# A change to a kernel

A Trainium2 kernel in raw Bass. Each change is traced through the code before it is run; then its result is given, and at the end why.

## The inputs

From the reference program:

~~~python
D_MODEL = 1024
BATCH = 1
SEQ = 256
DEPTH = 2
GRID_W = 64
N_MEM = 256
HEAD_DIM = 64
N_MIXERS = 4
MIXER_WIDTH = D_MODEL // N_MIXERS
MIXER_HEADS = MIXER_WIDTH // HEAD_DIM
D_MIX = N_MIXERS * MIXER_WIDTH
NA_KH_MAX = 8
NA_KW = 16
NA_QCB = 16
NA_KCB = 32
RET_CHUNK = 128
ROPE_BASE = 10000.0
POOL_WINDOWS = (2, 4, 8, 16)
POOL_GROUP = MIXER_WIDTH // 4
GDN_CHUNK = 64
CONV_K = 4
MEM_HEADS = 4
MEM_HEAD_DIM = D_MODEL // MEM_HEADS
N_GROUPS = 4
EXPERTS_PER_GROUP = 8
N_EXPERTS = N_GROUPS * EXPERTS_PER_GROUP
TOP_K = 2
D_EXPERT = D_MODEL // 2
MOE_BLOCK = 128
EPS = 1e-6
F32 = jnp.float32
IN_SPLITS = (3 * MIXER_WIDTH, 7 * MIXER_WIDTH, 8 * MIXER_WIDTH, 12 * MIXER_WIDTH)
P_IN = 12 * MIXER_WIDTH + 4 * MIXER_HEADS
kernel_name = 'hybrid_parallel_heads_encoder'
_drawn_inputs = setup_inputs
def setup_inputs(seed: int = 0) -> dict:
    key = jax.random.key(seed)
    k = jax.random.split(key, 28)
    L, D, W, H = DEPTH, D_MODEL, MIXER_WIDTH, MIXER_HEADS
    def nrm(i, shape, scale):
        return jax.random.normal(k[i], shape, F32) * scale
    def gain(i, shape):
        return 1.0 + 0.05 * jax.random.normal(k[i], shape, F32)
    dt = jnp.exp(jax.random.uniform(k[10], (L, 2, H), F32, math.log(1e-3), math.log(1e-1)))
    return {
        'x': nrm(0, (BATCH, SEQ, D), 1.0),
        'mem': nrm(1, (BATCH, N_MEM, D), 1.0),
        'mix_norm_g': gain(2, (L, D)),
        'w_in': nrm(3, (L, D, P_IN), D ** -0.5),
        'na_rpb': nrm(4, (L, H, 2 * NA_KH_MAX - 1, 2 * NA_KW - 1), 0.1),
        'ret_norm_g': gain(5, (L, W)),
        'pool_w': nrm(6, (L, len(POOL_WINDOWS), POOL_GROUP, POOL_GROUP), POOL_GROUP ** -0.5),
        'pool_scale': gain(7, (L, W)),
        'gdn_conv_w': nrm(8, (L, CONV_K, 3 * W), CONV_K ** -0.5),
        'gdn_a_log': jnp.log(jax.random.uniform(k[9], (L, 2, H), F32, 1.0, 16.0)),
        'gdn_dt_bias': dt + jnp.log(-jnp.expm1(-dt)),
        'gdn_norm_g': gain(11, (L, HEAD_DIM)),
        'w_out': nrm(12, (L, D_MIX, D), D_MIX ** -0.5),
        'mem_q_norm_g': gain(13, (L, D)),
        'mem_kv_norm_g': gain(14, (L, D)),
        'mem_w_q': nrm(15, (L, D, D), D ** -0.5),
        'mem_w_k': nrm(16, (L, D, D), D ** -0.5),
        'mem_w_v': nrm(17, (L, D, D), D ** -0.5),
        'mem_w_o': nrm(18, (L, D, D), D ** -0.5),
        'ffn_norm_g': gain(19, (L, D)),
        'w_group': nrm(20, (L, D, N_GROUPS), D ** -0.5),
        'b_group': nrm(21, (L, N_GROUPS), 0.01),
        'w_router': nrm(22, (L, D, N_EXPERTS), D ** -0.5),
        'b_router': nrm(23, (L, N_EXPERTS), 0.01),
        'w_gate': nrm(24, (L, N_EXPERTS, D, D_EXPERT), D ** -0.5),
        'w_up': nrm(25, (L, N_EXPERTS, D, D_EXPERT), D ** -0.5),
        'w_down': nrm(26, (L, N_EXPERTS, D_EXPERT, D), D_EXPERT ** -0.5),
        'final_norm_g': gain(27, (D,)),
    }
def setup_inputs(seed=0):
    import zlib
    import numpy as np
    out = dict(_drawn_inputs(seed))
    spreads = {}
    factors = {'na_rpb': 3.076, 'mem_q_norm_g': 2.876, 'b_group': 8.0, 'b_router': 3.359}
    for name, (base, spread) in spreads.items():
        noise = np.random.default_rng([zlib.crc32(name.encode()), seed]).standard_normal(out[name].shape)
        drawn = base * np.exp(spread * noise) if base else spread * noise
        out[name] = jnp.asarray(drawn.astype(out[name].dtype))
    for name, factor in factors.items():
        out[name] = (out[name] * factor).astype(out[name].dtype)
    return out
~~~

## The kernel

This version passes the check below. Parts that the changes do not touch are left out, as marked.

~~~python
from contextlib import ExitStack
import numpy as np
import concourse.bass as bass
from concourse import mybir
F32 = mybir.dt.float32
I32 = mybir.dt.int32
U32 = mybir.dt.uint32
ALU = mybir.AluOpType
ACT = mybir.ActivationFunctionType
AX = mybir.AxisListType.X
P = 128
D = 1024
T = 256
TT = T // P
DC = D // P
DEPTH = 2
GRID_W = 64
ROWS = T // GRID_W
HD = 64
NH = 4
W = NH * HD
RPB_H, RPB_W = 15, 31
NE = 32
EPG = 8
NG = 4
DE = 512
CHUNK = 64
LEVELS = 6
QUAD = 4
SLOTS = 32
NQ = NE // QUAD
NSLOT = 4
ESLOT = 6
P_IN = 12 * W + 4 * NH
EPS = 1e-6
POOL_WINDOWS = (2, 4, 8, 16)
NEG = -1e30
PV_A, PQ_B, PK_B, PV_B, PG_B, PU_C, PG_D, PAB = 0, 256, 512, 768, 1024, 1280, 1536, 1792
PW = PAB + 4 * NH
CONSTS = {}
# ... lines 41 to 46 left out
NCONST = _at
def constant_tables():
    c = np.zeros((P, NCONST), np.float32)
    def put(name, value):
        at, width = CONSTS[name]
        c[:, at:at + width] = np.asarray(value, np.float32).reshape(P, width)
# ... lines 53 to 70 left out
    inv = np.float32(10000.0) ** (-np.arange(HD // 2, dtype=np.float32) / np.float32(HD // 2))
# ... lines 72 to 83 left out
    decay = np.stack([np.where(diff >= 0, np.exp(lg[h] * np.maximum(diff, 0)),
                               np.exp(lg[::-1][h] * np.maximum(-diff, 0))) for h in range(NH)]) * HD ** -0.5
# ... lines 86 to 93 left out
def encoder(nc, a, out, taps):
    ctx = ExitStack()
    with ctx:
        sb = lambda name, shape, dt=F32: ctx.enter_context(nc.sbuf_tensor(name, shape, dt))
        def wide(ap, n):
            return ap.rearrange("p (k o) -> p k o", o=1).to_broadcast([ap.shape[0], ap.shape[1], n])
        def again(ap, n):
            return ap.rearrange("p (o k) -> p o k", o=1).to_broadcast([ap.shape[0], n, ap.shape[1]])
# ... lines 102 to 104 left out
        xnT = sb("xnT", [P, DC, T])
        rpb = sb("rpb", [P, 2048])
        m1, m2, m3, m4 = (sb(f"m{k}", [P, 2048]) for k in (1, 2, 3, 4))
# ... lines 108 to 132 left out
        def c(name):
            at, width = CONSTS[name]
            return const[:, at:at + width]
        ident, anti, ones, blocks, before = c("ident"), c("anti"), c("ones"), c("blocks"), c("before")
# ... lines 137 to 145 left out
        bias = rpb[:, :].rearrange("p (t h k) -> p t h k", t=TT, h=NH)
        rot1 = m4[:, 0:1024].rearrange("p (t k) -> p t k", t=TT)
        rot2 = m4[:, 1024:2048].rearrange("p (t k) -> p t k", t=TT)
        bqkT = m3[:, 0:1024].rearrange("p (c t) -> p c t", c=4)
        retS = xn[:, :, :].rearrange("p t (u k) -> p (t u) k", k=512)
        ret_o = m4[:, 0:512]
        ret_s = m4[:, 512:1024]
        diffT = m3[0:HD, 1024:2048].rearrange("p (g t) -> p g t", g=4)
        units = lambda m: m.rearrange("p (u k) -> p u k", k=P)
        decay, lT, inv, invT = (units(m[:, :]) for m in (m1, m2, m3, m4))
        low = units(xn[:, :, :].rearrange("p t k -> p (t k)"))
        prod = units(rpb[:, :])
        qkv = conv_in[:, :, :].rearrange("p c t -> p (c t)")[:, 0:TT * 768].rearrange("p (t k) -> p t k", t=TT)
        qkT = xnT
        wT = m2[:, 0:1024].rearrange("p (d t f k) -> p d t f k", d=2, t=TT, f=2)
        qdT = m2[:, 1024:2048].rearrange("p (d t f k) -> p d t f k", d=2, t=TT, f=2)
        uval = m3[:, 0:1024].rearrange("p (u k) -> p u k", k=HD)
        decays = tables[:, 0:2048].rearrange("p (h k) -> p h k", h=NH)
        pools = tables[:, 2048:4096].rearrange("p (g s t) -> p g s t", g=4, s=TT)
        vbeta, kdec, kstate, qdec = (tables[:, 1024 * k:1024 * (k + 1)].rearrange("p (u k) -> p u k", k=HD) for k in range(4))
        xnf = xn[:, :, :].rearrange("p t k -> p (t k)")
        gdn_o = xnf[:, 1024:2048]
        state = small[:, 0:256].rearrange("p (d f e) -> p d f e", d=2, f=2)
        vnew = small[:, 256:512].rearrange("p (a f e) -> p a f e", a=2, f=2)
# ... lines 170 to 193 left out
        bank = [ctx.enter_context(nc.psum_tensor(f"bank{k}", [P, 512], F32)) for k in range(8)]
        sem = lambda name: ctx.enter_context(nc.semaphore(name))
# ... lines 196 to 201 left out
        mixer_sems = []
        def lsem(name):
            s = sem(name)
            mixer_sems.append(s)
            return s
        def esem(name):
            s = sem(name)
            layer_sems.append(s)
            return s
# ... lines 211 to 214 left out
        tables_in = lsem("tables_in")
        vec_full, vec_evac, act_full, act_evac = lsem("vec_full"), lsem("vec_evac"), lsem("act_full"), lsem("act_evac")
        vec_step, act_step, pool_step = lsem("vec_step"), lsem("act_step"), lsem("pool_step")
        squares, means, rstds, normed = lsem("squares"), lsem("means"), lsem("rstds"), lsem("normed")
        maxed, exped, probs_ready = lsem("maxed"), lsem("exped"), lsem("probs_ready")
        rotated, ret_silu, ret_var, ret_rstd, ret_done = lsem("rotated"), lsem("ret_silu"), lsem("ret_var"), lsem("ret_rstd"), lsem("ret_done")
        conved, conv_silu, qk_sums, qk_rstd, qk_ready = lsem("conved"), lsem("conv_silu"), lsem("qk_sums"), lsem("qk_rstd"), lsem("qk_ready")
        gate_in, gate_exp, gate_in2, gate_ln, g_ready = lsem("gate_in"), lsem("gate_exp"), lsem("gate_in2"), lsem("gate_ln"), lsem("g_ready")
        gdiff, gexp, dec_exp, dec_masked, low_ready = lsem("gdiff"), lsem("gexp"), lsem("dec_exp"), lsem("dec_masked"), lsem("low_ready")
        lT_ready, inv0_ready, scaled, vnew_ready = lsem("lT_ready"), lsem("inv0_ready"), lsem("scaled"), lsem("vnew_ready")
        state_ready, gdn_var, gdn_rstd, gdn_silu, gdn_done = lsem("state_ready"), lsem("gdn_var"), lsem("gdn_rstd"), lsem("gdn_silu"), lsem("gdn_done")
        r_max, r_exp, ind_ready, np_ready = lsem("r_max"), lsem("r_exp"), lsem("ind_ready"), lsem("np_ready")
        sel_built, sel_turned, selwT_ready, x_added = esem("sel_built"), esem("sel_turned"), esem("selwT_ready"), esem("x_added")
        gathered, xg_ready = [esem(f"gathered{k}") for k in range(2)], [esem(f"xg_ready{k}") for k in range(2)]
        gate_full, up_full, silu_ready, hid_ready = esem("gate_full"), esem("up_full"), esem("silu_ready"), esem("hid_ready")
        hid_turned, hidT_ready, y_full = esem("hid_turned"), esem("hidT_ready"), [esem(f"y_full{k}") for k in range(2)]
        y_ready, scattered = [esem(f"y_ready{k}") for k in range(2)], [esem(f"scattered{k}") for k in range(4)]
        units_free = esem("units_free")
        layer_done, quad_ready = esem("layer_done"), esem("quad_ready")
        ranks_moved = esem("ranks_moved")
        PRE_UNITS = 16
        slot = lambda n: n % NSLOT
        U_DQK, U_DVG, U_TOK, U_AQK, U_MK, U_MV, U_OUT, U_MQ, U_MO = 0, 1, 2, 5, 6, 8, 10, 12, 14
        last_reader = {}
        done = {}
        filled = {}
# ... lines 241 to 244 left out
        def _(pe):
            pe.wait_ge(const_in, 16)
            pe.wait_ge(preset, 2)
            with pe.Fori(0, DEPTH) as l:
# ... lines 249 to 251 left out
                def fill(r):
                    n = count[r]
                    if n >= 4:
                        pe.wait_ge(evac[r], n - 3)
                    return bank[(0 if r == "v" else 4) + n % 4]
                def end(r, mm, name=None, units=()):
                    mm.then_inc(full[r], 1)
                    count[r] += 1
                    if name:
                        done[name] = (evac[r], count[r])
                        filled[name] = (full[r], count[r])
                    for u in units:
                        last_reader[u] = (full[r], count[r])
                def need(name):
                    pe.wait_ge(*done[name])
                def unit(n):
                    if n < NSLOT:
                        pe.wait_ge(first_in[n], 16 * l + 16)
                    else:
                        pe.wait_ge(unit_in[slot(n)], 16 * (n // NSLOT))
                def turn_x(name, src, k):
                    pe.wait_ge(normed, 2 * (k + 1))
                    for t in range(TT):
                        for g in range(2):
                            b = fill("v")
                            for q in range(4):
                                mm = pe.transpose(b[:, q * P:(q + 1) * P], src[:, t, (4 * g + q) * P:(4 * g + q + 1) * P], ident)
                            end("v", mm, name)
                def feature_major(n, f, rhsT, r, name):
                    w = ring3(n, 512)
                    b = fill(r)
                    for q in range(2):
                        for ch in range(DC):
                            mm = pe.matmul(b[:, q * T:(q + 1) * T], w[:, ch, (f + q) * P:(f + q + 1) * P], rhsT[:, ch, :],
                                           start=ch == 0, stop=ch == DC - 1)
                    end(r, mm, name, (n,))
                def token_major(n, t, lhsT, r, name):
                    w = ring3(n, 512)
                    b = fill(r)
                    for ch in range(DC):
                        mm = pe.matmul(b[:, :], lhsT[:, ch, t * P:(t + 1) * P], w[:, ch, :], start=ch == 0, stop=ch == DC - 1)
                    end(r, mm, name, (n,))
                def memory_keys(n, f):
                    need("memT")
                    unit(U_MK + n)
                    feature_major(U_MK + n, f, memT, "a", "memK")
                def memory_values(n, t):
                    unit(U_MV + n)
                    token_major(U_MV + n, t, memT, "a", "memV")
                def turn_probs(k):
                    for h in range(NH):
                        pe.wait_ge(probs_ready, NH * k + h + 1)
                        b = fill("a")
                        for kc in range(2):
                            for t in range(TT):
                                mm = pe.transpose(b[:, (2 * kc + t) * P:(2 * kc + t + 1) * P], prob[:, h, t, kc * P:(kc + 1) * P], ident)
                        end("a", mm, f"probT{k}{h}")
# ... lines 309 to 455 left out
                    for t in range(TT):
                        mm = pe.transpose(b[:, f * T + t * P:f * T + (t + 1) * P], ret_o[:, t * W + f * P:t * W + (f + 1) * P], ident)
                end("v", mm, "yB")
                memory_keys(1, 0)
                for q in range(4):
                    pe.wait_ge(inv0_ready, q + 1)
                    b = fill("a")
                    for k in range(4):
                        mm = pe.transpose(b[:, k * P:(k + 1) * P], invT[:, 4 * q + k, :], ident)
                    end("a", mm, f"inv{q}")
                    done[f"inv0{q}"] = done[f"inv{q}"]
                for n in range(1, LEVELS):
                    pe.wait_ge(low_ready, 2 * n)
                    for q in range(4):
                        need(f"inv{q}")
                        b = fill("a")
                        for k in range(4):
                            u = 4 * q + k
                            mm = pe.matmul(b[:, k * P:(k + 1) * P], low[:, u, :], inv[:, u, :], start=True, stop=True)
                        end("a", mm, f"prod{q}")
                        if q == 3:
                            filled[f"low_used{n}"] = filled["prod3"]
                    for q in range(4):
                        need(f"prod{q}")
                        if n > 1:
                            need(f"invT{q}")
                        if n < LEVELS - 1:
                            b = fill("v")
                            for k in range(4):
                                u = 4 * q + k
                                mm = pe.matmul(b[:, k * P:(k + 1) * P], invT[:, u, :], prod[:, u, :], start=True, stop=True)
                            end("v", mm, f"inv{q}")
                        b = fill("v")
                        for k in range(4):
                            u = 4 * q + k
                            mm = pe.matmul(b[:, k * P:(k + 1) * P], prod[:, u, :], invT[:, u, :], start=True, stop=True)
                        end("v", mm, f"invT{q}")
                pe.wait_ge(scaled, 4)
                for d in range(2):
                    b = fill("a")
                    for t in range(TT):
                        for f in range(2):
                            u0 = (2 * d + t) * NH + 2 * f
                            mm = pe.transpose(b[:, (2 * t + f) * P:(2 * t + f + 1) * P],
                                              qdec[:, u0:u0 + 2, :].rearrange("p u k -> p (u k)"), ident)
                    end("a", mm, "qdT")
                need("invT3")
                for d in range(2):
                    b = fill("a")
                    for k in range(8):
                        u = 8 * d + k
                        mm = pe.matmul(b[:, k * HD:(k + 1) * HD], invT[:, u, :], vbeta[:, u, :], start=True, stop=True)
                    end("a", mm, "uval")
                for d in range(2):
                    b = fill("a")
                    for par in range(2):
# ... lines 512 to 518 left out
                for s in range(4):
                    where = [(d, (s if d == 0 else 3 - s) // 2, (s if d == 0 else 3 - s) % 2) for d in range(2)]
                    if s:
# ... lines 522 to 530 left out
                        for par in range(2):
# ... lines 532 to 537 left out
                            end("a", mm, f"gdn_q{s}")
                    pe.wait_ge(vnew_ready, 4 * (s + 1))
                    if s < 3:
                        for d, t, hf in where:
# ... lines 542 to 624 left out
                    def unit(n):
                        pe.wait_ge(expert_in[n % ESLOT], 16 * (n // ESLOT + 1) + 16 * (12 // ESLOT) * use)
                        return ring[:, n % ESLOT, :].rearrange("p (e k) -> p e k", e=QUAD)
# ... lines 628 to 679 left out
        def _(v):
# ... lines 681 to 686 left out
            with v.Fori(0, DEPTH) as l:
                n_own = [0]
                n_in = [0]
                def own(ins):
                    n_own[0] += 1
                    ins.then_inc(vec_step, 1)
                    v.wait_ge(vec_step, n_own[0])
                def take():
                    v.wait_ge(vec_full, n_in[0] + 1)
                    return bank[n_in[0] % 4]
                def taken(ins):
                    n_in[0] += 1
                    ins.then_inc(vec_evac, 1)
                    v.wait_ge(vec_evac, n_in[0])
                def norm(src, dst, k):
                    v.wait_ge(squares, 2 * (k + 1))
                    v.tensor_scalar(ss[:, k, 2:4], ss[:, k, 0:2], 1.0 / D, EPS, ALU.mult, ALU.add).then_inc(means, 1)
                    v.wait_ge(rstds, k + 1)
                    for t in range(TT):
                        v.tensor_scalar(dst[:, t, :], src[:, t, :], rstd[:, k, t:t + 1], None, ALU.mult).then_inc(normed, 1)
                def take_turned(dstT, k):
                    for t in range(TT):
                        for g in range(2):
                            b = take()
                            taken(v.tensor_tensor(dstT[:, 4 * g:4 * g + 4, t * P:(t + 1) * P], b[:, :].rearrange("p (c k) -> p c k", c=4),
                                                  wide(gains[:, k, 4 * g:4 * g + 4], P), ALU.mult))
                mx = dsm[:, 240:248].rearrange("p (h t) -> p h t", t=TT)
                def scores(mask):
                    for h in range(NH):
                        b = take()
                        bv = b[:, :].rearrange("p (t k) -> p t k", t=TT)
                        if mask:
                            taken(v.tensor_tensor(prob[:, h], bv, again(c("band"), TT), ALU.add))
                        else:
                            taken(v.tensor_copy(prob[:, h], bv))
                        own(v.tensor_reduce(mx[:, h, :], prob[:, h], AX, ALU.max))
                        v.tensor_scalar(mx[:, h, :], mx[:, h, :], -1.0, None, ALU.mult).then_inc(maxed, 1)
                def weights(k):
                    for h in range(NH):
                        v.wait_ge(exped, 2 * (NH * k + h + 1))
                        own(v.reciprocal(stat[:, 2 * h:2 * h + 2], stat2[:, 2 * h:2 * h + 2]))
                        v.tensor_tensor(prob[:, h], prob[:, h], wide(stat[:, 2 * h:2 * h + 2], T), ALU.mult).then_inc(probs_ready, 1)
# ... lines 729 to 739 left out
                for k in range(4):
                    for ch in range(6):
# ... lines 742 to 746 left out
                        if k < 3:
                            n_own[0] += 1
                            ins.then_inc(vec_step, 1)
                        else:
                            ins.then_inc(conved, 1)
                        if k < 3 and ch == 5:
                            v.wait_ge(vec_step, n_own[0])
                for t in range(TT):
                    v.wait_ge(*done[f"gate{t}"])
                ab = projv[:, :, PAB:PAB + 16]
                t16 = lambda k: dcol(k).rearrange("p (t u) -> p t u", t=TT)
# ... lines 758 to 774 left out
                for n in range(2):
                    v.wait_ge(*done[f"tok{n}0"])
                for t in range(TT):
                    src = projv[:, t, PQ_B:PQ_B + 512].rearrange("p (h k) -> p h k", k=HD)
# ... lines 779 to 806 left out
                weights(0)
                v.wait_ge(*filled["probT03"])
                gc4 = unit_col(GC)
                for d in range(2):
# ... lines 811 to 822 left out
                taken(v.tensor_copy(ret_o, b[:, :]))
                o3 = ret_o.rearrange("p (u k) -> p u k", k=HD)
                s3 = ret_s.rearrange("p (u k) -> p u k", k=HD)
                own(v.tensor_reduce(stat[:, 0:8], o3, AX, ALU.add))
                own(v.tensor_scalar(stat[:, 0:8], stat[:, 0:8], 1.0 / HD, None, ALU.mult))
                own(v.tensor_tensor(o3, o3, wide(stat[:, 0:8], HD), ALU.subtract))
                own(v.tensor_tensor(s3, o3, o3, ALU.mult))
                own(v.tensor_reduce(stat[:, 0:8], s3, AX, ALU.add))
                v.tensor_scalar(stat[:, 8:16], stat[:, 0:8], 1.0 / HD, EPS, ALU.mult, ALU.add).then_inc(ret_var, 1)
                v.wait_ge(dec_masked, 4)
                v.wait_ge(*filled["probT03"])
                for par in range(2):
                    b = take()
                    for d in range(2):
                        u0 = (2 * d + par) * 4
                        ins = v.tensor_tensor(lT[:, u0:u0 + 4, :], b[:, :].rearrange("p (u k) -> p u k", u=4), decay[:, u0:u0 + 4, :], ALU.mult)
                    taken(ins)
                for par in range(2):
                    b = take()
# ... lines 842 to 857 left out
                for q in range(4):
                    d = q // 2
                    o = invT[:, 4 * q:4 * q + 4, :]
                    own(v.tensor_tensor(o, lT[:, 4 * q:4 * q + 4, :], again(level[:, 0, d, :], 4), ALU.mult))
                    v.tensor_tensor(o, again(ident, 4), o, ALU.subtract).then_inc(inv0_ready, 1)
                b4, e4, s4 = unit_col(BETA), unit_col(EGC), unit_col(ESL)
                be4 = unit_col(T0)
                def scale_rows(dst, w, col):
                    for d in range(2):
                        for par in range(2):
                            for t in range(TT):
                                u0 = ((2 * d + par) * TT + t) * 2
                                v4 = qkv[:, t, :].rearrange("p (w f a k) -> p w a f k", w=3, f=2, a=2)
                                ins = v.tensor_tensor(dst[:, u0:u0 + 2, :], v4[:, w, par], wide(col[:, t, d, par::2], HD), ALU.mult)
                    ins.then_inc(scaled, 1)
                for n in range(1, LEVELS):
                    for q in range(4):
                        for m in ((inv, invT) if n < LEVELS - 1 else (invT,)):
                            if n == 1 and m is inv:
                                v.wait_ge(*done[f"inv0{q}"])
                            b = take()
                            o = m[:, 4 * q:4 * q + 4, :]
                            taken(v.tensor_tensor(o, o, b[:, :].rearrange("p (u k) -> p u k", u=4), ALU.subtract))
                    if n == 1:
                        v.wait_ge(gexp, 3)
                        v.wait_ge(*filled["diffT"])
                        own(v.tensor_tensor(dcol(T0), dcol(BETA), dcol(EGC), ALU.mult))
                        scale_rows(vbeta, 2, b4)
                    if n == 2:
                        scale_rows(kdec, 1, be4)
                    if n == 3:
                        scale_rows(kstate, 1, s4)
                        for d in range(2):
                            for t in range(TT):
                                ins = v.tensor_tensor(qdec[:, (2 * d + t) * NH:(2 * d + t + 1) * NH, :], qkv[:, t, 0:W].rearrange("p (h k) -> p h k", h=NH),
                                                      wide(e4[:, t, d, :], HD), ALU.mult)
                        ins.then_inc(scaled, 1)
                v.wait_ge(*done["uval"])
                ov = gdn_o.rearrange("p (d t f a e) -> p d t a f e", d=2, t=TT, f=2, a=2)
                u6 = uval.rearrange("p (d a t f) e -> p d a t f e", d=2, a=2, t=TT)
                for s in range(4):
                    where = [(d, (s if d == 0 else 3 - s) // 2, (s if d == 0 else 3 - s) % 2) for d in range(2)]
                    for par in range(2):
                        if s:
                            b = take()
                        for d, t, hf in where:
                            r = slice(hf * HD, (hf + 1) * HD)
                            if s:
                                v.tensor_tensor(vnew[r, par], u6[r, d, par, t], b[r, 0:P].rearrange("p (f e) -> p f e", f=2), ALU.subtract).then_inc(vnew_ready, 1)
                            else:
                                v.tensor_copy(vnew[r, par], u6[r, d, par, t]).then_inc(vnew_ready, 1)
                        if s:
                            taken(v.tensor_copy(stat2[:, 0:1], b[:, 0:1]))
# ... lines 911 to 922 left out
                    if s:
                        v.wait_ge(*done[f"gdn_q{s}"])
                    b = take()
                    for d, t, hf in where:
# ... lines 927 to 946 left out
                def add_to_x():
                    for n in range(2):
                        for t in range(TT):
                            b = take()
                            o = x[:, t, n * 512:(n + 1) * 512]
                            taken(v.tensor_tensor(o, o, b[:, :], ALU.add))
# ... lines 953 to 1054 left out
        def _(s):
            s.wait_ge(x_in, 16)
            with s.Fori(0, DEPTH) as l:
                n_in = [0]
                def take():
                    s.wait_ge(act_full, n_in[0] + 1)
                    return bank[4 + n_in[0] % 4]
                def taken(ins):
                    n_in[0] += 1
                    ins.then_inc(act_evac, 1)
                def squares_of(src, junk, k):
                    for t in range(TT):
                        s.activation(junk[:, t, :], src[:, t, :], ACT.Square, accum_out=ss[:, k, t:t + 1]).then_inc(squares, 1)
                def exps(k):
                    for h in range(NH):
                        s.wait_ge(maxed, NH * k + h + 1)
                        for t in range(TT):
                            s.activation(prob[:, h, t, :], prob[:, h, t, :], ACT.Exp, bias=dsm[:, 240 + 2 * h + t:241 + 2 * h + t],
                                         accum_out=stat2[:, 2 * h + t:2 * h + t + 1]).then_inc(exped, 1)
                def memory_keys(n, f):
                    b = take()
                    taken(s.copy(memK[:, 4 * n + f:4 * n + f + 2, :], b[:, :].rearrange("p (c t) -> p c t", c=2)))
                def memory_values(n, t):
                    b = take()
                    taken(s.copy(memV[:, t, n * 512:(n + 1) * 512], b[:, :]))
# ... lines 1080 to 1087 left out
                for ch in range(6):
                    s.wait_ge(conved, ch + 1)
                    s.activation(convT[:, ch, :], convT[:, ch, :], ACT.Silu).then_inc(conv_silu, 1)
                s.wait_ge(*done["gate1"])
                s.activation(projv[:, :, PG_D:PG_D + W], projv[:, :, PG_D:PG_D + W], ACT.Silu).then_inc(gdn_silu, 1)
                s.wait_ge(gate_in, 1)
# ... lines 1094 to 1099 left out
                for n in range(1, 3):
                    b = take()
                    taken(s.copy(projv[:, 0, n * 512:(n + 1) * 512], b[:, :]))
                s.wait_ge(*done["tok21"])
                s.wait_ge(*done["tok20"])
                s.activation(projv[:, :, PG_B:PG_B + W], projv[:, :, PG_B:PG_B + W], ACT.Silu).then_inc(ret_silu, 1)
                b = take()
# ... lines 1107 to 1116 left out
                s.activation(dcol(ESL), dcol(T0), ACT.Exp).then_inc(gexp, 1)
                s.wait_ge(*done["gc"])
                s.activation(egl, egl, ACT.Exp).then_inc(gexp, 1)
                for h in range(NH):
# ... lines 1121 to 1127 left out
                for q in range(4):
                    s.wait_ge(vec_evac, done["gc"][1] + q + 1)
                    o = decay[:, 4 * q:4 * q + 4, :]
                    s.activation(o, o, ACT.Exp).then_inc(dec_exp, 1)
                memory_keys(0, 2)
                for f in range(2):
                    b = take()
                    taken(s.copy(diffT[:, 2 * f:2 * f + 2, :], b[0:HD, :].rearrange("p (c t) -> p c t", c=2)))
                memory_keys(1, 0)
                for q in range(4):
                    b = take()
                    taken(s.copy(inv[:, 4 * q:4 * q + 4, :], b[:, :].rearrange("p (u k) -> p u k", u=4)))
                for n in range(1, LEVELS):
                    for q in range(4):
                        b = take()
                        taken(s.copy(prod[:, 4 * q:4 * q + 4, :], b[:, :].rearrange("p (u k) -> p u k", u=4)))
                for d in range(2):
                    b = take()
                    taken(s.copy(qdT[:, d].rearrange("p t f k -> p (t f) k"), b[:, :].rearrange("p (u k) -> p u k", u=4)))
                for d in range(2):
                    b = take()
                    taken(s.copy(uval[:, 8 * d:8 * d + 8, :], b[:, :].rearrange("p (u k) -> p u k", u=8)))
                for d in range(2):
                    b = take()
                    taken(s.copy(wT[:, d].rearrange("p t f k -> p (t f) k"), b[:, :].rearrange("p (u k) -> p u k", u=4)))
# ... lines 1153 to 1164 left out
                memory_values(1, 1)
                s.wait_ge(*done["x_mix1"])
                squares_of(x, xn, 2)
                for n in range(2):
# ... lines 1169 to 1175 left out
                for h in range(NH):
                    b = take()
                    taken(s.copy(attT[:, 2 * h:2 * h + 2, :], b[:, :].rearrange("p (c t) -> p c t", c=2)))
                s.wait_ge(*done["x_mem1"])
                squares_of(x, xn, 3)
                s.wait_ge(r_max, 1)
# ... lines 1182 to 1185 left out
                def expert_pass(it):
                    s.wait_ge(sel_turned, it)
                    s.copy(selwT, bank[2][:, 0:T].rearrange("p (t k) -> p t k", t=TT)).then_inc(selwT_ready, 1)
                    s.wait_ge(gate_full, it)
                    s.activation(silu_g, bank[3][:, :], ACT.Silu).then_inc(silu_ready, 1)
                    s.wait_ge(hid_turned, it)
                    s.copy(hidT, bank[5][:, :].rearrange("p (c s) -> p c s", c=4)).then_inc(hidT_ready, 1)
                    for n in range(2):
                        s.wait_ge(y_full[n], it)
                        s.copy(y_e[:, n * 512:(n + 1) * 512], bank[6 + n][:, :]).then_inc(y_ready[n], 1)
                with s.Fori(0, rounds) as k:
                    with s.Fori(0, NQ) as q:
# ... lines 1198 to 1204 left out
        def _(g):
            g.wait_ge(preset, 2)
            g.wait_ge(const_in, 16)
            with g.Fori(0, DEPTH) as l:
                def root(k):
                    g.wait_ge(means, k + 1)
                    g.tensor_tensor(rstd[:, k, :], ss[:, k, 2:4], mhalf[:, 0:2], ALU.pow).then_inc(rstds, 1)
# ... lines 1212 to 1214 left out
                g.tensor_tensor(stat, stat2, mhalf[:], ALU.pow).then_inc(qk_rstd, 1)
                for q in range(4):
                    g.wait_ge(dec_exp, q + 1)
                    o = decay[:, 4 * q:4 * q + 4, :]
                    g.tensor_tensor(o, o, again(tri[:, q // 2, :], 4), ALU.mult).then_inc(dec_masked, 1)
                g.wait_ge(ret_var, 1)
                g.tensor_tensor(stat[:, 0:8], stat[:, 8:16], mhalf[:, 0:8], ALU.pow).then_inc(ret_rstd, 1)
                g.wait_ge(inv0_ready, 4)
                for n in range(1, LEVELS):
                    if n > 1:
                        g.wait_ge(*filled[f"low_used{n - 1}"])
                    for d in range(2):
                        g.tensor_tensor(low[:, 8 * d:8 * d + 8, :], lT[:, 8 * d:8 * d + 8, :], again(level[:, n, d, :], 8), ALU.mult).then_inc(low_ready, 1)
                g.wait_ge(gdn_var, 1)
                g.tensor_tensor(stat[:, 0:8], stat[:, 8:16], mhalf[:, 0:8], ALU.pow).then_inc(gdn_rstd, 1)
                root(2)
                root(3)
                g.drain().then_inc(layer_done, 1)
                g.wait_ge(layer_go, l + 1)
                g.sem_inc(layer_seen, 1)
            g.wait_ge(last_mean, 1)
            g.tensor_tensor(rstd[:, 0, :], ss[:, 0, 2:4], mhalf[:, 0:2], ALU.pow).then_inc(last_rstd, 1)
        @block.sync
        def _(sp):
            def unit_source(layer, n):
                names = {U_DQK: ("w_in", 2048), U_DVG: ("w_in", 2560), U_TOK: ("w_in", 512), U_TOK + 1: ("w_in", 1024),
                         U_TOK + 2: ("w_in", 1536), U_AQK: ("w_in", 0)}
                for u, name in ((U_MK, "mem_w_k"), (U_MV, "mem_w_v"), (U_OUT, "w_out"), (U_MQ, "mem_w_q"), (U_MO, "mem_w_o")):
                    names[u], names[u + 1] = (name, 0), (name, 512)
                name, lo = names[n]
                w = a[name][layer:layer + 1] if isinstance(layer, int) else a[name][bass.ds(layer, 1)]
                return w[:, :, lo:lo + 512].rearrange("l (c p) n -> p (l c) n", p=P)
            def unit_tile(n):
                return ring[:, slot(n), :].rearrange("p (c k) -> p c k", c=DC)
            sp.dma_start(x[:], a["x"].rearrange("b (t p) d -> p (b t) d", p=P)).then_inc(x_in, 16)
            sp.dma_start(const[:], a["consts"]).then_inc(const_in, 16)
            for k, name in enumerate(("mix_norm_g", "mem_q_norm_g", "mem_kv_norm_g", "ffn_norm_g", "ffn_norm_g")):
                order = "l (c p) -> p l c" if k < 4 else "l (p c) -> p l c"
                sp.dma_start(all_gains[:, k, :, :], a[name].rearrange(order, p=P), allow_slow_non_contiguous=True).then_inc(gains_in, 16)
            for n in range(NSLOT):
                sp.dma_start(unit_tile(n), unit_source(0, n)).then_inc(first_in[n], 16)
            with sp.Fori(0, DEPTH) as l:
                lay = lambda name: a[name][bass.ds(l, 1)]
                n_par = [0]
                def param(dst, src):
                    sp.dma_start(dst, src, allow_slow_non_contiguous=True).then_inc(params_in, 16)
                    n_par[0] += 1
                sp.dma_start(mem_tok, a["mem"].rearrange("b (t p) d -> p (b t) d", p=P)).then_inc(mem_in, 16)
# ... lines 1263 to 1285 left out
                def expert_unit(n, first):
                    name, k = (("w_gate", n), ("w_up", n - 4), ("w_down", n - 8))[n // 4]
                    rows_of = a[name].rearrange("l e (p c) f -> (l e) p (c f)", p=P)[bass.ds(first, QUAD)]
                    sp.dma_start(ring[:, n % ESLOT, :].rearrange("p (e k) -> p e k", e=QUAD),
                                 rows_of[:, :, 1024 * k:1024 * (k + 1)].rearrange("e p k -> p e k")).then_inc(expert_in[n % ESLOT], 16)
                RELEASE = (1, 2, 3, 4, 4, 5, 6, 7, 7, 8, 9, 10)
                def units(q, lo, hi, released):
                    first = sp.snap(l * NE + QUAD * q)
                    for n in range(lo, hi):
                        sp.wait_ge(units_free, released + RELEASE[(n + 12 - ESLOT) % 12])
                        if n == lo or n % 4 == 0:
                            sp.sem_inc(pass_seen, 1)
                        expert_unit(n, first)
                for n in range(NSLOT, PRE_UNITS):
                    if n == U_MO:
                        sp.wait_ge(*filled["yD"])
                        expert_unit(4, l * NE)
                    sp.wait_ge(*last_reader[n - NSLOT])
                    sp.dma_start(unit_tile(n), unit_source(l, n)).then_inc(unit_in[slot(n)], 16)
                for n in (0, 1, 5, 2, 3):
                    if n == 5:
                        sp.wait_ge(*filled["mem_scores"])
                    else:
                        sp.wait_ge(*last_reader[PRE_UNITS - NSLOT + n])
# ... lines 1310 to 1337 left out
N_PARAMS = 16
_INS = ("x", "mem", "mix_norm_g", "w_in", "na_rpb", "ret_norm_g", "pool_w", "pool_scale", "gdn_conv_w", "gdn_a_log", "gdn_dt_bias",
        "gdn_norm_g", "w_out", "mem_q_norm_g", "mem_kv_norm_g", "mem_w_q", "mem_w_k", "mem_w_v", "mem_w_o", "ffn_norm_g", "w_group",
        "b_group", "w_router", "b_router", "w_gate", "w_up", "w_down", "final_norm_g")
def kernel(**inputs):
    import concourse.bacc as _bacc
    from concourse.bass_utils import run_bass_kernel_spmd as _run
    nc = _bacc.Bacc("TRN2", target_bir_lowering=False, num_devices=1)
    small_tables, big_tables = constant_tables()
    arrays = {name: np.ascontiguousarray(inputs[name]) for name in _INS}
    arrays["consts"], arrays["big_consts"] = small_tables, big_tables
    a = {name: nc.dram_tensor(f"in_{name}", v.shape, F32, kind="ExternalInput").ap() for name, v in arrays.items()}
    out = nc.dram_tensor("out_0", (1, T, D), F32, kind="ExternalOutput").ap()
    encoder(nc, a, out, {})
    r = _run(nc, [{f"in_{name}": v for name, v in arrays.items()}], core_ids=[0])
    return r.results[0]["out_0"]
~~~

## The check

Each version is built for the chip and then run in the instruction-level simulator with its race detector on. The run must end, and the outputs must be finite and agree with the reference within bounds. A version can fail by a data race, a semaphore race, a deadlock, NaN or inf, wrong values, a read of memory that it has not written, or a refusal by the build. The simulator fills memory that was never written with NaN and refuses most reads of bytes that still belong to an earlier tile. The race detector takes semaphore waits and drains, with what follows from them, as order. Queue order serves between TensorE's matmuls and transposes, except in the row-tile case below; on another engine it does not order a compute instruction's write after an earlier compute instruction's read, whatever the distance. It also counts as data races, when nothing orders them, two engines on one PSUM bank and 32-partition quadrant, reads included; two matmuls from different row tiles of one tiling mode into one bank and quadrant; and two Pool instructions in which different Q7 cores both read or both write the same 16 partitions, the cores being counted from each operand's start partition. A wait on an engine's compute instruction covers its earlier compute instructions. Most reads of SBUF or PSUM bytes last written under another tensor's name are refused, padding included.

## Change 1, to the kernel above

~~~diff
--- before.py
+++ after.py
@@ -152,11 +152,15 @@
         ret_s = m4[:, 512:1024]
         diffT = m3[0:HD, 1024:2048].rearrange("p (g t) -> p g t", g=4)
         units = lambda m: m.rearrange("p (u k) -> p u k", k=P)
-        decay, lT, inv, invT = (units(m[:, :]) for m in (m1, m2, m3, m4))
+        decay, lT, invT = (units(m[:, :]) for m in (m1, m2, m4))
         low = units(xn[:, :, :].rearrange("p t k -> p (t k)"))
         prod = units(rpb[:, :])
         qkv = conv_in[:, :, :].rearrange("p c t -> p (c t)")[:, 0:TT * 768].rearrange("p (t k) -> p t k", t=TT)
         qkT = xnT
+        dense = lambda m: m.rearrange("p (u k) -> p u k", k=CHUNK)
+        inv_d, invT_d = dense(m3[:, 0:1024]), dense(m3[:, 1024:2048])
+        prod_d = dense(xnT[:, 0:4, :].rearrange("p c t -> p (c t)"))
+        half = [slice(hf * CHUNK, (hf + 1) * CHUNK) for hf in range(2)]
         wT = m2[:, 0:1024].rearrange("p (d t f k) -> p d t f k", d=2, t=TT, f=2)
         qdT = m2[:, 1024:2048].rearrange("p (d t f k) -> p d t f k", d=2, t=TT, f=2)
         uval = m3[:, 0:1024].rearrange("p (u k) -> p u k", k=HD)
@@ -221,7 +225,7 @@
         conved, conv_silu, qk_sums, qk_rstd, qk_ready = lsem("conved"), lsem("conv_silu"), lsem("qk_sums"), lsem("qk_rstd"), lsem("qk_ready")
         gate_in, gate_exp, gate_in2, gate_ln, g_ready = lsem("gate_in"), lsem("gate_exp"), lsem("gate_in2"), lsem("gate_ln"), lsem("g_ready")
         gdiff, gexp, dec_exp, dec_masked, low_ready = lsem("gdiff"), lsem("gexp"), lsem("dec_exp"), lsem("dec_masked"), lsem("low_ready")
-        lT_ready, inv0_ready, scaled, vnew_ready = lsem("lT_ready"), lsem("inv0_ready"), lsem("scaled"), lsem("vnew_ready")
+        prod_zeros, invT_ready, prod_dense, inv0_ready, scaled, vnew_ready = lsem("prod_zeros"), lsem("invT_ready"), lsem("prod_dense"),  lsem("inv0_ready"), lsem("scaled"), lsem("vnew_ready")
         state_ready, gdn_var, gdn_rstd, gdn_silu, gdn_done = lsem("state_ready"), lsem("gdn_var"), lsem("gdn_rstd"), lsem("gdn_silu"), lsem("gdn_done")
         r_max, r_exp, ind_ready, np_ready = lsem("r_max"), lsem("r_exp"), lsem("ind_ready"), lsem("np_ready")
         sel_built, sel_turned, selwT_ready, x_added = esem("sel_built"), esem("sel_turned"), esem("selwT_ready"), esem("x_added")
@@ -462,34 +466,30 @@
                     b = fill("a")
                     for k in range(4):
                         mm = pe.transpose(b[:, k * P:(k + 1) * P], invT[:, 4 * q + k, :], ident)
-                    end("a", mm, f"inv{q}")
-                    done[f"inv0{q}"] = done[f"inv{q}"]
+                    end("a", mm, f"inv{q // 2}")
+                done["inv00"], done["inv01"] = done["inv0"], done["inv1"]
+                pe.wait_ge(prod_zeros, 2)
+                def product(out, d, left, right):
+                    for k in range(8):
+                        mm = pe.matmul(out[:, k * CHUNK:(k + 1) * CHUNK], left[:, 8 * d + k, :], right[:, 8 * d + k, :], start=True, stop=True)
+                    return mm
                 for n in range(1, LEVELS):
-                    pe.wait_ge(low_ready, 2 * n)
-                    for q in range(4):
-                        need(f"inv{q}")
+                    for d in range(2):
+                        pe.wait_ge(low_ready, 2 * (n - 1) + d + 1)
+                        need(f"inv{d}")
                         b = fill("a")
-                        for k in range(4):
-                            u = 4 * q + k
-                            mm = pe.matmul(b[:, k * P:(k + 1) * P], low[:, u, :], inv[:, u, :], start=True, stop=True)
-                        end("a", mm, f"prod{q}")
-                        if q == 3:
-                            filled[f"low_used{n}"] = filled["prod3"]
-                    for q in range(4):
-                        need(f"prod{q}")
-                        if n > 1:
-                            need(f"invT{q}")
+                        end("a", product(b, d, low, inv_d), f"prod{d}")
+                        filled[f"low_used{n}{d}"] = filled[f"prod{d}"]
+                    for d in range(2):
                         if n < LEVELS - 1:
+                            pe.wait_ge(prod_dense, 2 * (n - 1) + d + 1)
+                            pe.wait_ge(invT_ready, 2 * (n - 1) + d + 1)
                             b = fill("v")
-                            for k in range(4):
-                                u = 4 * q + k
-                                mm = pe.matmul(b[:, k * P:(k + 1) * P], invT[:, u, :], prod[:, u, :], start=True, stop=True)
-                            end("v", mm, f"inv{q}")
+                            end("v", product(b, d, invT, prod_d), f"inv{d}")
+                        need(f"prod{d}")
+                        pe.wait_ge(invT_ready, 2 * (n - 1) + d + 1)
                         b = fill("v")
-                        for k in range(4):
-                            u = 4 * q + k
-                            mm = pe.matmul(b[:, k * P:(k + 1) * P], prod[:, u, :], invT[:, u, :], start=True, stop=True)
-                        end("v", mm, f"invT{q}")
+                        end("v", product(b, d, prod, invT_d))
                 pe.wait_ge(scaled, 4)
                 for d in range(2):
                     b = fill("a")
@@ -499,7 +499,7 @@
                             mm = pe.transpose(b[:, (2 * t + f) * P:(2 * t + f + 1) * P],
                                               qdec[:, u0:u0 + 2, :].rearrange("p u k -> p (u k)"), ident)
                     end("a", mm, "qdT")
-                need("invT3")
+                pe.wait_ge(invT_ready, 2 * LEVELS)
                 for d in range(2):
                     b = fill("a")
                     for k in range(8):
@@ -829,6 +829,8 @@
                 own(v.tensor_tensor(s3, o3, o3, ALU.mult))
                 own(v.tensor_reduce(stat[:, 0:8], s3, AX, ALU.add))
                 v.tensor_scalar(stat[:, 8:16], stat[:, 0:8], 1.0 / HD, EPS, ALU.mult, ALU.add).then_inc(ret_var, 1)
+                for h, other in (half, half[::-1]):
+                    v.memset(prod[h, :, other], 0.0).then_inc(prod_zeros, 1)
                 v.wait_ge(dec_masked, 4)
                 v.wait_ge(*filled["probT03"])
                 for par in range(2):
@@ -870,14 +872,24 @@
                                 v4 = qkv[:, t, :].rearrange("p (w f a k) -> p w a f k", w=3, f=2, a=2)
                                 ins = v.tensor_tensor(dst[:, u0:u0 + 2, :], v4[:, w, par], wide(col[:, t, d, par::2], HD), ALU.mult)
                     ins.then_inc(scaled, 1)
+                v.wait_ge(inv0_ready, 4)
+                for d in range(2):
+                    for h in half:
+                        ins = v.tensor_copy(invT_d[h, 8 * d:8 * d + 8, :], invT[h, 8 * d:8 * d + 8, h])
+                    ins.then_inc(invT_ready, 1)
                 for n in range(1, LEVELS):
-                    for q in range(4):
-                        for m in ((inv, invT) if n < LEVELS - 1 else (invT,)):
-                            if n == 1 and m is inv:
-                                v.wait_ge(*done[f"inv0{q}"])
+                    for d in range(2):
+                        u8 = slice(8 * d, 8 * d + 8)
+                        if n < LEVELS - 1:
+                            if n == 1:
+                                v.wait_ge(*done[f"inv0{d}"])
                             b = take()
-                            o = m[:, 4 * q:4 * q + 4, :]
-                            taken(v.tensor_tensor(o, o, b[:, :].rearrange("p (u k) -> p u k", u=4), ALU.subtract))
+                            taken(v.tensor_tensor(inv_d[:, u8, :], inv_d[:, u8, :], b[:, :].rearrange("p (u k) -> p u k", u=8), ALU.subtract))
+                        b = take()
+                        taken(v.tensor_tensor(invT_d[:, u8, :], invT_d[:, u8, :], b[:, :].rearrange("p (u k) -> p u k", u=8), ALU.subtract))
+                        for h in half:
+                            ins = v.tensor_copy(invT[h, u8, h], invT_d[h, u8, :])
+                        ins.then_inc(invT_ready, 1)
                     if n == 1:
                         v.wait_ge(gexp, 3)
                         v.wait_ge(*filled["diffT"])
@@ -1136,11 +1148,18 @@
                 memory_keys(1, 0)
                 for q in range(4):
                     b = take()
-                    taken(s.copy(inv[:, 4 * q:4 * q + 4, :], b[:, :].rearrange("p (u k) -> p u k", u=4)))
+                    for h in half:
+                        ins = s.copy(inv_d[h, 4 * q:4 * q + 4, :], b[h, :].rearrange("p (u k) -> p u k", u=4)[:, :, h])
+                    taken(ins)
                 for n in range(1, LEVELS):
-                    for q in range(4):
+                    for d in range(2):
                         b = take()
-                        taken(s.copy(prod[:, 4 * q:4 * q + 4, :], b[:, :].rearrange("p (u k) -> p u k", u=4)))
+                        bv = b[:, :].rearrange("p (u k) -> p u k", u=8)
+                        if n < LEVELS - 1:
+                            s.copy(prod_d[:, 8 * d:8 * d + 8, :], bv).then_inc(prod_dense, 1)
+                        for h in half:
+                            ins = s.copy(prod[h, 8 * d:8 * d + 8, h], bv[h])
+                        taken(ins)
                 for d in range(2):
                     b = take()
                     taken(s.copy(qdT[:, d].rearrange("p t f k -> p (t f) k"), b[:, :].rearrange("p (u k) -> p u k", u=4)))
@@ -1221,9 +1240,9 @@
                 g.tensor_tensor(stat[:, 0:8], stat[:, 8:16], mhalf[:, 0:8], ALU.pow).then_inc(ret_rstd, 1)
                 g.wait_ge(inv0_ready, 4)
                 for n in range(1, LEVELS):
-                    if n > 1:
-                        g.wait_ge(*filled[f"low_used{n - 1}"])
                     for d in range(2):
+                        if n > 1:
+                            g.wait_ge(*filled[f"low_used{n - 1}{d}"])
                         g.tensor_tensor(low[:, 8 * d:8 * d + 8, :], lT[:, 8 * d:8 * d + 8, :], again(level[:, n, d, :], 8), ALU.mult).then_inc(low_ready, 1)
                 g.wait_ge(gdn_var, 1)
                 g.tensor_tensor(stat[:, 0:8], stat[:, 8:16], mhalf[:, 0:8], ALU.pow).then_inc(gdn_rstd, 1)
~~~

### Trace

1. Hunks in order.
 - Aliases: `inv` becomes `inv_d = m3[:, 0:1024]` and new `invT_d = m3[:, 1024:2048]`, each [128,16,64]. New `prod_d` is `xnT[:, 0:4, :]`, 4*256 = 1024 columns. `half` gives two 64-wide slices.
 - Semaphores: `lT_ready` goes; `prod_zeros`, `invT_ready`, `prod_dense` come.
 - PE: `product` issues eight 64-column matmuls per direction; waits are per `d`.
 - PE: `need("invT3")` becomes `invT_ready >= 12`.
 - Vector: two memsets of `prod` off-diagonal blocks, the first copy into `invT_d`, and a new update loop.
 - Scalar: compact `inv_d` copies; `prod_d` and two diagonal `prod` copies per bank.
 - Pool: `low_used` waits become per direction.

2. Shapes and algebra. `left[:, 8*d+k, :]` is [128,128] and `right` [128,64], so the output is [128,64]. Eight fill 512 fp32 columns, one bank. Every matmul has `start=True` and accumulates nothing, so clearing bank bits harms no neighbour. With a block-diagonal left operand, each 64-row half multiplies its own dense block. `product(b, d, prod, invT_d)` equals the old `prod.T @ invT`, and `product(b, d, invT, prod_d)` the old inverse product.

3. Are the three left operands block-diagonal? `prod` gets zeros from `v.memset(prod[h, :, other], 0.0)`: rows 0:64 at columns 64:128, then the reverse. Scalar fills only `prod[h, 8*d:8*d+8, h]`. `invT` starts as identity minus `lT` masked by `level[:, 0]`; later writes touch only `invT[h, u8, h]`. `low` is masked likewise. The masks are in `constant_tables`, partly left out; chunks of 64 with six levels fit masks within a block.

4. Bank order on the vector ring. PE at n=1 ends inv d0, invT d0, inv d1, invT d1. The vector loop takes inv then invT for each d: the same sequence. At n=5 both do only invT d0 and d1. On the act ring PE ends four inv transposes, then two prods per level; scalar takes four, then two per level. Counts match.

5. Semaphore values. `invT_ready`: the initial copies give 1 and 2; n=1 gives 3 and 4; n=5 gives 11 and 12. PE waits for 1 and 2 at n=1, 5 and 6 at n=3, 9 and 10 at n=5, then 12 = `2 * LEVELS`. `prod_dense` rises twice for n=1..4 and reaches 8; PE's last wait is 2*3+2 = 8. `prod_zeros` reaches 2. Each has one incrementing engine. `low_ready` is 1, 2 at n=1 and 9, 10 at n=5, as Pool produces it. No wait exceeds its supply.

6. Can it deadlock? Pool at n=2, d=0 needs the `filled` count of `low_used10`, a full count raised by PE without waiting for Pool's n=2. PE's n=1 second loop needs scalar's copies and the vector's initial copies. Those copies need `inv0_ready` at 4, which the vector has already incremented. No cycle.

7. Names. At q=1 and q=3 the `end` calls leave `done["inv0"]` and `done["inv1"]` at the second transpose of each direction. These are saved as `inv00` and `inv01` before reuse. Vector's `done[f"inv0{d}"]` finds them, and they are act_evac counts. No printed line uses `lT_ready`.

8. Does the vector's early `invT_d` write meet `diffT` in m3[0:64, 1024:2048]? Previously scalar overwrote that area only after taking the inverse transposes. PE prints `end("v", mm, "yB")`, then `memory_keys(1, 0)`, then those transposes. The vector must take `yB` before its update loop, because its takes follow ring order. No take is printed between the inverse setup and that loop, so the `yB` take precedes `v.wait_ge(inv0_ready, 4)`. A PE reader of `diffT` had to precede the transposes, since scalar then overwrote it in the old version. The Trainium skill's PSUM page says matmuls start and complete in program order, so the `yB` full count covers that read.

9. `prod_d` over `qkT`: scalar writes it after taking a prod bank. PE reads of `qkT` for the lT products and of `xnT` for projections come earlier in PE order. Could a later reader of `qkT` exist? The printed recurrence uses `qdT`, `qdec`, `invT` and `vbeta`; lines 512 to 537 are partly left out. The tensor name stays `xnT`, so no foreign-name read arises.

10. Write-after-read on the vector engine. Queue order does not suffice by the check's rules; the Trainium skill also warns that DRAIN does not make a same-engine read-after-write safe. The initial `invT` read is followed by `taken(...)`, which waits for vec_evac before `invT` is rewritten. At n=4, d=1 the copies read `invT_d`; n=5, d=0's `taken` waits before n=5, d=1 writes those units. The d=0 reads at n=4 are covered by n=4, d=1's waits. The `invT_d` to `invT` copy follows the same wait, closing read-after-write.

11. PE reads against those writes. PE reads `invT` for the inverse product, then `invT_d`; the vector writes both after taking the later bank, so both reads are complete. `inv_d` is rewritten after the inv bank, later in PE order than `product(b, d, low, inv_d)`. Scalar's rewriting of `prod` and `prod_d` at n+1 follows a prod bank that PE issues after all its n products.

12. Partial increments. Scalar attaches act_evac to the second half-copy; a wait on it covers the first and the `prod_d` copy. The bank is refilled only after that. PE waits `need(f"prod{d}")` before using `prod`.

13. The memset target `rpb` is the former `bias`. `scores` has already taken the score banks and `own` waits precede the memset, so a PE reader for those scores and vector readers are covered. Another alias of `rpb` could sit in lines left out; nothing printed shows one. Partition starts 0 and 64 agree on both operands of every half copy, and each half copy has a single input, so none has the two SBUF inputs in different quadrants that the vector quadrant hazard needs.

14. Tail: `uval` over `inv_d` is written by scalar after PE saw `invT_ready` 12, past all vector and PE uses. `qdT` over `lT` follows PE's `low_ready` 10, so Pool's reads are done.

15. No printed fault remains. The riskiest new accesses are the early vector writes into `m3` and `rpb`; the `yB` take closes the first, the score takes and `own` waits the second, subject to unseen aliases. A pass is forecast.

Verdict before the run: it passes the check (chance of passing: 77 in 100).

### Result

The version passed the check.

## Why change 1 passed

A near version failed with a data race:

~~~text
RaceCondition: Single-core race (core 0)
READ(m4) without proper synchronization with prior op WRITE(m4) which is DVE instruction #157, but this READ is only synchronized with DVE instructions through #156.
Prior Instruction I-1944 : DVE TensorTensor wait:S[vec_step]>=61 out=[dt.float32@m4_set+1536:[[2048, 128], [1, 512]]] in=[dt.float32@const_set:[[2993, 128], [0, 4], [1, 128]], dt.float32@m4_set+1536:[[2048, 128], [1, 512]]] op=AluOpType.subtract  update:S[inv0_ready]++1
Current Instruction I-1947 : DVE TensorCopy out=[dt.float32@m3_set+1536:[[2048, 64], [1, 512]]] in=[dt.float32@m4_set+1024:[[2048, 64], [128, 8], [1, 64]]] 
~~~

From that version to this one:

~~~diff
--- before.py
+++ after.py
@@ -873,4 +873,5 @@
                                 ins = v.tensor_tensor(dst[:, u0:u0 + 2, :], v4[:, w, par], wide(col[:, t, d, par::2], HD), ALU.mult)
                     ins.then_inc(scaled, 1)
+                v.wait_ge(inv0_ready, 4)
                 for d in range(2):
                     for h in half:
@@ -886,11 +887,8 @@
                             taken(v.tensor_tensor(inv_d[:, u8, :], inv_d[:, u8, :], b[:, :].rearrange("p (u k) -> p u k", u=8), ALU.subtract))
                         b = take()
-                        bv = b[:, :].rearrange("p (u k) -> p u k", u=8)
+                        taken(v.tensor_tensor(invT_d[:, u8, :], invT_d[:, u8, :], b[:, :].rearrange("p (u k) -> p u k", u=8), ALU.subtract))
                         for h in half:
-                            ins = v.tensor_tensor(invT[h, u8, h], invT_d[h, u8, :], bv[h], ALU.subtract)
-                        if n < LEVELS - 1:
-                            ins = v.tensor_tensor(invT_d[:, u8, :], invT_d[:, u8, :], bv, ALU.subtract)
-                        taken(ins)
-                        v.sem_inc(invT_ready, 1)
+                            ins = v.tensor_copy(invT[h, u8, h], invT_d[h, u8, :])
+                        ins.then_inc(invT_ready, 1)
                     if n == 1:
                         v.wait_ge(gexp, 3)
~~~

The easiest place to break is the first copy from `invT` into `invT_d`. The vector engine itself writes `invT` just before, in `v.tensor_tensor(o, again(ident, 4), o, ALU.subtract).then_inc(inv0_ready, 1)`. The passing version puts `v.wait_ge(inv0_ready, 4)` before `ins = v.tensor_copy(invT_d[h, 8 * d:8 * d + 8, :], invT[h, 8 * d:8 * d + 8, h])`.

The near version lacks that wait, and its message names this pair. I-1944 writes m4 columns 1536 to 2047, the q=3 block. I-1947 reads m4 from column 1024 into m3 from 1536, which is d=1 and the first half. Its read is ordered only through DVE instruction #156, while the writer is #157. The wait for 4 covers all four increments.

The rule comes from the message, and from the Trainium skill's vector page: queue order and DRAIN do not make a same-engine read-after-write safe.

Inside the level loop, `taken(...)` waits on `vec_evac` after `invT_d` is updated, before `ins = v.tensor_copy(invT[h, u8, h], invT_d[h, u8, :])`. The near version instead read `invT_d` and then overwrote it with no wait between. By the check's stated rule that is likely a second race, not run to a message.

On a chip. No chip run of this version is shown, and a pass in the simulator leaves that open.

The trace in hindsight. Step 10 came nearest: it refused queue order and checked the copies in the loop. It did not close the first `invT` read against the q=3 write, the pair the near run names. `v.wait_ge(inv0_ready, 4)` closes that; steps 6 and 8 mention the wait only for deadlock and for `yB`.

Steps 3, 8, 9 and 13 rested partly on left-out lines: the level masks, the `diffT` reader, later `xnT` readers and other uses of `rpb`. The pass settles these for the simulator's check only.

To carry over. When a change makes the vector engine read a buffer that it wrote just before for another engine, check for a drain or a wait from which that write's completion follows, such as one on the write's own semaphore up to its last increment, before the read.
